# A change to a kernel

A Trainium2 kernel in Tile. Each change is traced through the code before it is run; then its result is given, and at the end why.

## The inputs

From the reference program:

~~~python
D_MODEL = 1024
BATCH = 1
SEQ = 256
DEPTH = 1
CHUNK = 64
LEFT_CHUNKS = 8
BAND = LEFT_CHUNKS + 1
N_HEADS = 16
HEAD_DIM = 64
D_ATTN = N_HEADS * HEAD_DIM
MAX_REL = 128
D_RNN = D_MODEL
N_RG_BLOCKS = 16
RG_BLOCK = D_RNN // N_RG_BLOCKS
CONV_W = 4
RG_C = 8.0
D_FF = ((8 * D_MODEL // 3 + 255) // 256) * 256
IN_COLS = 3 * D_ATTN + 2 * D_RNN + 2 * D_MODEL
EPS = 1e-6
NEG_INF = -1e30
DEPTH_2 = 2
N_A = DEPTH_2 // 2
N_B = DEPTH_2 - N_A
D_FF_2 = ((8 * D_MODEL // 3 + 127) // 128) * 128
FFN_RES_SCALE = 0.5
D_A = 2 * D_MODEL
CHUNK_2 = 128
SGU_GROUPS = 8
SGU_GROUP_DIM = D_A // SGU_GROUPS
SB_HEADS = 16
SB_HEAD_DIM = D_MODEL // SB_HEADS
SB_KV_HEADS = 4
SB_GROUP = SB_HEADS // SB_KV_HEADS
Q_BLOCK = 128
NORM_EPS = 1e-6
LN_EPS = 1e-5
_drawn_inputs = setup_inputs
def setup_inputs(seed=0):
    out = dict(first_inputs(seed))
    for name, value in second_inputs(seed + 1).items():
        if name != "x":
            out[name + "_2"] = value
    return out
def setup_inputs(seed=0):
    import zlib
    import numpy as np
    out = dict(_drawn_inputs(seed))
    spreads = {}
    factors = {'b_merge': 25.842,
     'conv_b': 3.2,
     'b_rg_r': 45.292,
     'b_rg_i': 30.01,
     'ffn_norm_2': 3.855,
     'mix_norm_2': 3.931,
     'a_ln_g_2': 32.289,
     'a_ln_b_2': 32.185,
     'a_b_s_2': 4.838,
     'kv_norm_2': 19.639,
     'final_norm_2': 8.295}
    for name, (base, spread) in spreads.items():
        noise = np.random.default_rng([zlib.crc32(name.encode()), seed]).standard_normal(out[name].shape)
        drawn = base * np.exp(spread * noise) if base else spread * noise
        out[name] = __import__('jax').numpy.asarray(drawn.astype(out[name].dtype))
    for name, factor in factors.items():
        out[name] = (out[name] * factor).astype(out[name].dtype)
    return out
~~~

## The kernel

This version passes the check below. Parts that the changes do not touch are left out, as marked.

~~~python
import numpy as np
import concourse.bacc as bacc
import concourse.bass as bass
import concourse.tile as tile
from concourse import mybir
from concourse.bass_utils import run_bass_kernel_spmd
from concourse.masks import make_identity
F32 = mybir.dt.float32
F32R = mybir.dt.float32r
BF16 = mybir.dt.bfloat16
AF = mybir.ActivationFunctionType
ALU = mybir.AluOpType
AX = mybir.AxisListType.X
PSUM = bass.MemoryType.PSUM
S = 256
D = 1024
# ... lines 17 to 22 left out
def ffn_plan(n):
    w, o = f"{n}_in", f"{n}_out"
    g = [[("K", w, kp, (0, NJ, 1, NJ + 1)) for kp in pair] for pair in ((0, 1), (2, 3))]
    for kind, i in ffn_order():
        if kind == "G":
            g.append([("A", w, i), ("A", w, NJ + i)])
        else:
            g.append([("R", o, 2 * i), ("R", o, 2 * i + 1)])
    return g
def ffn_order():
    seq, j, r = [("G", 2), ("G", 3), ("G", 4), ("R", 0)], 5, 1
    while j < NJ:
        for _ in range(2):
            if j < NJ:
                seq.append(("G", j))
                j += 1
        seq.append(("R", r))
        r += 1
    return seq + [("R", i) for i in range(r, NJ // 2)]
def kplan(w, cts):
    return [[("K", w, kp, cts) for kp in pair] for pair in ((0, 1), (2, 3))]
def aplan(w, cts):
# ... lines 45 to 50 stand in the diff
    g += aplan("w_in", range(48, 56))
    g += aplan("w_in", range(40, 48))
    g += kplan("w_in", (16, 17, 18, 19)) + kplan("w_in", (20, 21, 22, 23))
    g += aplan("w_in", (0, 8)) + rplan("rnn_out", 8)
    for j in range(1, 8):
        g += aplan("w_in", (j, 8 + j))
    g += rplan("attn_out", 8)
    g += kplan("w_o", (0, 1, 2, 3)) + kplan("w_o", (4, 5, 6, 7))
    g += ffn_plan("f0")
    g += ffn_plan("f1")
    for c in range(4):
        g += kplan("a_in", tuple(16 + 4 * c + i for i in range(4)))
    g += aplan("a_in", range(16)) + rplan("a_out", 16)
# ... lines 64 to 70 stand in the diff
PARAMS = [
    ("norm_mix_g", 8), ("conv_w", 32), ("conv_b", 8), ("b_r", 8), ("b_i", 8), ("lam", 8),
    ("b_merge", 16), ("norm_ffn_g", 8), ("final_norm_g", 8), ("ffn_norm", 32), ("mix_norm", 16),
    ("ln_g", 16), ("ln_b", 16), ("kv_norm", 8), ("final_norm", 8),
]
OFF = {}
NPAR = 0
for _n, _c in PARAMS:
    OFF[_n] = NPAR
    NPAR += _c
class Builder:
# ... lines 82 to 88 stand in the diff
        self.hl = {}
# ... lines 90 to 95 stand in the diff
        return self.wkp.tile([128, 2, 256], F32, tag="wk", name="wk")
    def acc(self):
        return self.accp.tile([128, 2, 256], F32, tag="acc", name="acc")
    def load(self, cuts=(0, 2048)):
        g = self.loads
        if g >= len(PLAN):
            return
        self.loads += 1
        t = self.rawp.tile([128, 2048], F32, tag="raw", name="raw")
        for a, b in zip(cuts, cuts[1:]):
            self.nc.sync.dma_start(t[:, a:b], self.dram["w"][g, :, a:b])
        self.raw[g] = t
    def prep(self, pieces=1):
        n = self.preps
        g, c = divmod(n, 2)
        if g >= len(PLAN):
            return
        self.preps += 1
        nc = self.nc
        raw = self.raw[g][:, c * 1024:(c + 1) * 1024]
        h = self.hlp.tile([128, 1024], F32R, tag="h", name="h")
        l = self.hlp.tile([128, 1024], F32R, tag="l", name="l")
        w = 1024 // pieces
        for i in range(pieces):
            s = slice(i * w, (i + 1) * w)
            nc.scalar.activation(h[:, s], raw[:, s], AF.Copy)
            nc.vector.tensor_tensor(l[:, s], raw[:, s], h[:, s].bitcast(F32), op=ALU.subtract)
        self.hl[n] = (h, l)
        if c == 1:
            del self.raw[g]
            if self.loads < g + 1 + NRAW:
                self.load()
    def spawn(self, gen):
        self.gens.append(gen)
    def rounds(self, n=2):
        for _ in range(n):
            keep = []
            for g in self.gens:
                try:
                    next(g)
                    keep.append(g)
                except StopIteration:
                    pass
            self.gens = keep
    def drain(self):
        while self.gens:
            self.rounds(1)
# ... lines 143 to 152 stand in the diff
            self.prep()
    def mm(self, out, lhsT, rhs, start, stop):
        self.nc.tensor.matmul(out, lhsT, rhs, start=start, stop=stop, skip_group_check=True)
    def mm3(self, out, wh, wl, xh, xl, start, stop):
        self.mm(out, wh, xh, start, False)
        self.mm(out, wh, xl, False, False)
        self.mm(out, wl, xh, False, stop)
    def pe_k(self, h, l, kp, xs, outs):
        XH, XL = xs
        order = [(kk, o) for kk in range(2) for o in range(4)]
        if kp == 3:
            order = [(kk, o) for o in range(4) for kk in range(2)]
        for kk, o in order:
            k = 2 * kp + kk
            s = slice(kk * 512 + o * 128, kk * 512 + o * 128 + 128)
            self.mm3(outs[o], h[:, s], l[:, s], XH[:, k, :], XL[:, k, :],
                     start=(k == 0 and o % 2 == 0), stop=(k == 7))
    def pe_a(self, h, l, xs, out, first):
        XH, XL = xs
        for k in range(8):
            s = slice(k * 128, k * 128 + 128)
            self.mm3(out, h[:, s], l[:, s], XH[:, k, :], XL[:, k, :], start=(first and k == 0), stop=(k == 7))
    def pe_r(self, h, l, zh, zl, accs, first, last):
        for o in range(8):
            s = slice(o * 128, o * 128 + 128)
            self.mm3(accs[o // 2][:, o % 2, :], h[:, s], l[:, s], zh, zl,
                     start=(first and o % 2 == 0), stop=last)
    def pe_nat(self, h, l, kp, xs, banks):
        XH, XL = xs
        for kk in range(2):
# ... lines 183 to 213 left out
    def rpow(self, dst, src):
        self.nc.gpsimd.tensor_tensor(dst, src, self.mhalf[:, 0:src.shape[1]], op=ALU.pow)
# ... lines 216 to 222 left out
        self.R, self.rcol = (self.Rkv, self.rckv) if kv else (self.Rt, self.rc)
# ... lines 224 to 226 left out
    def stats_b(self):
        self.bcast_mm(self.st, 1, self.rcol, False)
        self.nc.scalar.activation(self.R, self.st[:, 1, :], AF.Copy)
# ... lines 230 to 232 left out
        self.nc.vector.tensor_tensor(dst, bank, self.Rpair(), op=ALU.mult)
    def hl_split(self, src, zh, zl):
        self.nc.scalar.activation(zh, src, AF.Copy)
        self.nc.vector.tensor_tensor(zl, src, zh.bitcast(F32), op=ALU.subtract)
    def resid(self, p, bank, scale):
        if scale == 1.0:
            self.nc.vector.tensor_tensor(self.X[p], bank, self.X[p], op=ALU.add)
        else:
            self.nc.vector.scalar_tensor_tensor(self.X[p], bank, scale, self.X[p], op0=ALU.mult, op1=ALU.add)
    def setup(self):
        nc, dram = self.nc, self.dram
        self.P = self.sb("par", [128, NPAR])
        self.X = [self.sb(f"x{p}", [128, 2, 256]) for p in range(4)]
        self.XS = (self.sb("xh", [128, 8, 256], F32R), self.sb("xl", [128, 8, 256], F32R))
        self.RR = [self.sb(f"rr{i}", [128, 8, 256], F32R) for i in range(4)]
        self.SA = self.sb("sa", [128, 8 * 259])
        self.SL = {c: self.sb("s" + c, [128, 2048]) for c in "bcdfgh"}
        self.ident = self.sb("ident", [128, 128])
        self.ones = self.sb("ones", [128, 128])
        self.mhalf = self.sb("mhalf", [128, 2])
        self.Rt = self.sb("rt", [128, 256])
        self.R1 = self.sb("r1t", [128, 256])
        self.Rkv = self.sb("rkv", [128, 256])
        self.rckv = self.sb("rckv", [128, 2])
        self.v2 = self.sb("v2", [128, 2])
        self.rc = self.sb("rc", [128, 2])
# ... lines 259 to 267 stand in the diff
        self.load((0, 1024, 2048))
        self.load()
        make_identity(nc, self.ident)
# ... lines 271 to 276 stand in the diff
        return [t[:, i * w:(i + 1) * w].rearrange("p (a b) -> p a b", b=256) for i in range(n)]
    def start_k(self, kinds, outs, mids=None):
        for gi in range(2):
            self.group(kinds, lambda c, h, l, s: self.pe_k(h, l, s[2], self.XS, outs))
    def block1(self):
        nc, dram = self.nc, self.dram
        SA, SL, RR = self.SA, self.SL, self.RR
        g = lambda k: ("norm_mix_g", k)
        for p in range(4):
            self.split_h(p, self.X, g, self.XS)
            self.split_l(p, self.X, g, self.XS)
            self.prep(2 if p == 0 else 1)
        self.squares(self.X, self.sq)
        while self.preps < LA:
            self.prep()
        xr = SA.rearrange("p (a b) -> p a b", b=259)
        nc.gpsimd.memset(xr[:, :, 0:3], 0.0)
        gw = SL["h"].rearrange("p (a b) -> p a b", b=128)
        nc.gpsimd.dma_start(gw, dram["gates"])
        xc = SL["b"].rearrange("p (a b) -> p a b", b=256)
        rt = SL["c"].rearrange("p (a b) -> p a b", b=256)
        it = SL["d"].rearrange("p (a b) -> p a b", b=256)
        gr = SL["f"].rearrange("p (a b) -> p a b", b=256)
        gb = SL["g"].rearrange("p (a b) -> p a b", b=256)
        ga = SL["h"].rearrange("p (a b) -> p a b", b=256)
# ... lines 302 to 307 left out
        def a_group(dst_ev, first=None, hold=False):
            bank = self.wk()
            self.group((w, w), lambda c, h, l, s: self.pe_a(h, l, self.XS, bank[:, c, :], c == 0), mid=first,
                       end=None if hold else lambda: self.spawn(dst_ev(bank)))
# ... lines 312 to 320 left out
            def f(bank):
                self.mulR(dst[:, 2 * p:2 * p + 2, :], bank)
                yield
# ... lines 324 to 331 left out
        for cg in range(2):
            banks = [self.wk(), self.wk()]
# ... lines 334 to 338 left out
            for gi in range(2):
                self.group((("K", "w_in"),) * 2,
                           lambda c, h, l, s: self.pe_nat(h, l, s[2], self.XS, banks),
                           end=(lambda: self.spawn(v_ev())) if gi else None)
        qk = self.carve("b", 0, 2, 512)
        PT = self.carve("b", 1024, 2, 384) + self.carve("d", 1536, 1, 384) + self.carve("f", 1536, 1, 384)
        bias = self.carve("d", 0, 2, 768)
        sS = self.carve("f", 0, 4, 384)
        small = self.sb("att", [128, 4, 8])
        OH, OL = RR[2], RR[3]
        def att(j, bank, s_alloc, t_alloc):
# ... lines 350 to 364 left out
            ss = [sS[(2 * j + h) % 4] for h in range(2)]
# ... lines 366 to 371 left out
            def exps(h):
                nc.scalar.activation(ss[h][:, 0:128], ss[h][:, 0:128], AF.Exp, bias=sm[h][:, 0:1],
                                     accum_out=sm[h][:, 2:3])
                nc.scalar.activation(ss[h][:, 128:384], ss[h][:, 128:384], AF.Exp, bias=sm[h][:, 1:2],
                                     accum_out=sm[h][:, 3:4])
            def norm(h):
                nc.vector.reciprocal(sm[h][:, 4:6], sm[h][:, 2:4])
                nc.vector.tensor_scalar(ss[h][:, 0:128], ss[h][:, 0:128], sm[h][:, 4:5], None, op0=ALU.mult)
                nc.scalar.activation(ss[h][:, 128:384], ss[h][:, 128:384], AF.Copy, scale=sm[h][:, 5:6])
# ... lines 381 to 392 left out
            yield
            yield
            tps = []
            for h in range(2):
                pt = t_alloc().rearrange("p a b -> p (a b)")
                tps.append(pt)
                for c in range(3):
# ... lines 400 to 406 stand in the diff
            for kt in range(2):
                for h in range(2):
                    r = slice(64 * h, 64 * h + 64)
                    hc = slice((2 * j + h) * 64, (2 * j + h) * 64 + 64)
                    self.mm(ob[r, 0, kt * 128:256], V[:, kt, hc], pts[h][:, kt * 256:kt * 128 + 256], kt == 0, kt == 1)
            self.hl_split(ob[:, 0, :], OH[:, j, :], OL[:, j, :])
            yield
        def qk_group(j):
            pool = self.wk if j in (0, 6, 7) else self.acc
            bank = self.wk()
            self.group((w, w), lambda c, h, l, s: self.pe_a(h, l, self.XS, bank[:, c, :], c == 0),
                       end=lambda: self.spawn(att(j, bank, pool, pool)))
        qk_group(0)
        accs = [self.acc() for _ in range(4)]
        for r in range(4):
            self.group((("R", "rnn_out"),) * 2,
                       lambda c, h, l, s: self.pe_r(h, l, RR[0][:, s[2], :], RR[1][:, s[2], :], accs,
# ... lines 424 to 430 stand in the diff
        for j in range(1, 8):
            qk_group(j)
        accs2 = [self.acc() for _ in range(4)]
        MH, ML = RR[0], RR[1]
        for r in range(3):
            self.group((("R", "attn_out"),) * 2,
# ... lines 437 to 443 stand in the diff
            sl = slice(2 * p, 2 * p + 2)
            nc.vector.tensor_tensor(ML[:, sl, :], ga[:, sl, :], MH[:, sl, :].bitcast(F32), op=ALU.subtract)
        self.tail_group("attn_out", (6, 7), lambda k: (OH[:, k, :], OL[:, k, :]), accs2, merge, merge_l)
        self.drain()
        gf = lambda k: ("norm_ffn_g", k)
        for half in range(2):
            b = [self.wk(), self.wk()]
            outs = [b[0][:, 0, :], b[0][:, 1, :], b[1][:, 0, :], b[1][:, 1, :]]
# ... lines 452 to 458 stand in the diff
            for gi in range(2):
                self.group((("K", "w_o"),) * 2,
                           lambda c, h, l, s: self.pe_k(h, l, s[2], (MH, ML), outs),
                           end=fin if gi else None)
        self.squares(self.X, self.sq)
    def carve(self, c, off, n, w):
        return [self.SL[c][:, off + i * w:off + (i + 1) * w] for i in range(n)]
    def lru(self, xr, xc, rt, it, gr, gb, ga, gw):
        nc, P = self.nc, self.par
        SA, SL, RR = self.SA, self.SL, self.RR
        A2 = SA[:, 0:2048]
        def conv(k):
            nc.scalar.activation(xc[:, k, :], xr[:, k, 0:256], AF.Identity, bias=P("conv_b", k), scale=P("conv_w", k))
            for j in range(1, 4):
                nc.vector.scalar_tensor_tensor(xc[:, k, :], xr[:, k, j:j + 256], P("conv_w", 8 * j + k), xc[:, k, :],
                                               op0=ALU.mult, op1=ALU.add)
        def c_const():
            lam = P("lam", 0, 8)
            t = self.sb("lamt", [128, 4, 8])
# ... lines 478 to 480 left out
            nc.scalar.activation(u, u, AF.Exp, scale=-1.0)
            nc.vector.tensor_scalar(q, u, 2.0, None, op0=ALU.add)
# ... lines 483 to 485 left out
            nc.vector.tensor_scalar(u, q, 1.0 / 15, 1.0 / 13, op0=ALU.mult, op1=ALU.add)
            for d in (11, 9, 7, 5, 3, 1):
                nc.vector.tensor_tensor(u, u, q, op=ALU.mult)
                nc.vector.tensor_scalar(u, u, 1.0 / d, None, op0=ALU.add)
            nc.vector.tensor_tensor(u, u, s, op=ALU.mult)
            nc.vector.tensor_scalar(ng, ng, 0.0, None, op0=ALU.max)
            nc.vector.scalar_tensor_tensor(u, u, 2.0, ng, op0=ALU.mult, op1=ALU.add)
# ... lines 493 to 498 stand in the diff
            yield
            yield
        for p in range(4):
            banks = [self.acc(), self.acc()]
            for wi in range(2):
                for f in range(2):
                    self.mm(banks[wi][:, f, :], gw[:, wi * 8 + 2 * p + f, :], xc[:, 2 * p + f, :], f == 0, True)
            if p < 2:
                conv(2 * p + 4)
            yield
            for f in range(2):
                k = 2 * p + f
                nc.scalar.activation(rt[:, k, :], banks[0][:, f, :], AF.Sigmoid, bias=P("b_r", k))
            yield
            if p < 2:
                conv(2 * p + 5)
# ... lines 515 to 524 stand in the diff
            nc.scalar.activation(tt[:, k, :], rt[:, k, :], AF.Tanh, scale=self.c8[:, k:k + 1])
            if k % 2:
                yield
        for k in range(8):
            nc.scalar.activation(aa[:, k, :], rt[:, k, :], AF.Exp, scale=self.nc8[:, k:k + 1])
            if k % 2:
# ... lines 531 to 537 stand in the diff
        for i in range(2):
# ... lines 539 to 545 stand in the diff
            nc.vector.tensor_tensor_scan(hh[:, k, :], aa[:, k, :], it[:, k, :], 0.0, op0=ALU.mult, op1=ALU.add)
            if k % 2:
                sl = slice(k - 1, k + 1)
                nc.scalar.activation(gr[:, sl, :], gr[:, sl, :], AF.Gelu_apprx_tanh)
                yield
        for p in range(4):
            sl = slice(2 * p, 2 * p + 2)
            nc.vector.tensor_tensor(hh[:, sl, :], hh[:, sl, :], gr[:, sl, :], op=ALU.mult)
# ... lines 554 to 574 stand in the diff
                for i, k in enumerate(ks):
                    s = slice(o * 128, o * 128 + 128)
                    zh, zl = zf(k)
                    self.mm3(accs[p][:, o % 2, :], hl[i][0][:, s], hl[i][1][:, s], zh, zl, start=False, stop=(i == 1))
            fin(p)
            if p:
                fin_l(p - 1)
        fin_l(3)
        self.rounds(1)
        self.prep()
        self.prep()
    def ffn(self, n, fin, fin_l, stats=None, nat=False):
        nc = self.nc
        a, r = ("A", f"{n}_in"), ("R", f"{n}_out")
        HH, HL = self.RR[0], self.RR[1]
        tmp = [self.SA[:, i * 512:(i + 1) * 512].rearrange("p (a b) -> p a b", b=256) for i in range(4)]
        def ev(j, bank):
# ... lines 592 to 598 left out
            self.hl_split(t[:, 1, :], HH[:, j % 8, :], HL[:, j % 8, :])
# ... lines 600 to 607 left out
        accs = None
        for kind, i in ffn_order():
            if kind == "G":
# ... lines 611 to 613 left out
                self.group((a, a), lambda c, h, l, s: self.pe_a(h, l, self.XS, bank[:, c, :], c == 0),
                           mid={2: sa, 3: first}.get(i),
                           end=None if i == 2 else lambda: self.spawn(ev(i, bank)))
            elif i < NJ // 2 - 1:
                if accs is None:
                    accs = self.ffn_accs(nat)
                self.group((r, r), lambda c, h, l, s: (self.pe_rn if nat else self.pe_r)(
                    h, l, HH[:, s[2] % 8, :], HL[:, s[2] % 8, :], accs, not nat and s[2] == 0, False))
        zf = lambda k: (HH[:, k % 8, :], HL[:, k % 8, :])
        if nat:
            self.tail_nat(f"{n}_out", (NJ - 2, NJ - 1), zf, accs, fin)
        else:
            self.tail_group(f"{n}_out", (NJ - 2, NJ - 1), zf, accs, lambda p: fin(p, accs[p]), fin_l)
    def ffn_accs(self, nat):
        accs = [self.acc() for _ in range(4)]
        if nat:
            for b in range(4):
                t, cg = divmod(b, 2)
                for i in range(4):
                    k = 4 * cg + i
                    self.mm(accs[b][:, i // 2, (i % 2) * 128:(i % 2) * 128 + 128],
                            self.X[k // 2][:, k % 2, t * 128:(t + 1) * 128], self.ident2, i == 0, False)
        return accs
    def pe_rn(self, h, l, zh, zl, accs, first, last, banks=range(4)):
        for b in banks:
            t, cg = divmod(b, 2)
            out = accs[b].rearrange("p a b -> p (a b)")
            s, ts = slice(cg * 512, cg * 512 + 512), slice(t * 128, t * 128 + 128)
            self.mm(out, zh[:, ts], h[:, s], first, False)
            self.mm(out, zh[:, ts], l[:, s], False, False)
            self.mm(out, zl[:, ts], h[:, s], False, last)
# ... lines 645 to 652 stand in the diff
                self.pe_rn(hl[i][0], hl[i][1], *zf(k), accs, False, i == 1, (b,))
            fin(b, accs[b])
    def boundary(self, scale, g, xs=None):
        xs = xs or self.XS
        def fin(p, bank):
            self.resid(p, bank, scale)
            self.split_h(p, self.X, g, xs)
        def fin_l(p):
            self.split_l(p, self.X, g, xs)
        return fin, fin_l
    def block2(self):
        nc, dram, P = self.nc, self.dram, self.par
        SA, SL, RR = self.SA, self.SL, self.RR
        XG = self.view("c", 4)
        def fin(p, bank):
            self.resid(p, bank, 1.0)
            for f in range(2):
                k = 2 * p + f
                nc.vector.tensor_scalar(XG[p][:, f, :], self.X[p][:, f, :], P("final_norm_g", k), None, op0=ALU.mult)
            self.split_h(p, XG, lambda k: ("ffn_norm", k), self.XS)
        def fin_l(p):
            self.split_l(p, XG, lambda k: ("ffn_norm", k), self.XS)
        self.ffn("f0", fin, fin_l)
# ... lines 676 to 704 left out
        fin, fin_l = self.boundary(0.5, lambda k: ("mix_norm", k))
        self.ffn("f1", fin, fin_l, stats=(sa, sbb))
        self.squares(self.X, self.sq)
        fin, fin_l = self.boundary(1.0, lambda k: ("ffn_norm", 8 + k))
# ... lines 709 to 711 left out
        fin, fin_l = self.boundary(0.5, lambda k: ("ffn_norm", 16 + k))
# ... lines 713 to 723 left out
        fin, fin_l = self.boundary(0.5, lambda k: ("mix_norm", 8 + k))
# ... lines 725 to 729 left out
        def kv_emit(c, h, l, s):
            kp = s[2]
            XH, XL = KX
            for kk in range(2):
                k = 2 * kp + kk
                for o in range(2):
                    sl = slice(kk * 512 + o * 128, kk * 512 + o * 128 + 128)
                    self.mm3(kb[:, o, :], h[:, sl], l[:, sl], XH[:, k, :], XL[:, k, :], k == 0 and o == 0, k == 7)
                sl = slice(kk * 512 + 256, kk * 512 + 512)
                for t in range(2):
                    ts = slice(t * 128, t * 128 + 128)
                    self.mm(vb[:, t, :], XH[:, k, ts], h[:, sl], k == 0 and t == 0, False)
                    self.mm(vb[:, t, :], XH[:, k, ts], l[:, sl], False, False)
                    self.mm(vb[:, t, :], XL[:, k, ts], h[:, sl], False, k == 7)
        for gi in range(2):
            self.group((("K", "kv"),) * 2, kv_emit)
        def kv_ev(R=self.R, rcol=self.rcol):
            nc.vector.tensor_tensor(Kt, kb, R.unsqueeze(1).to_broadcast([128, 2, 256]), op=ALU.mult)
            for t in range(2):
                nc.scalar.activation(Vt[:, t, :], vb[:, t, :], AF.Copy, scale=rcol[:, t:t + 1])
            yield
        self.spawn(kv_ev())
        fin, fin_l = self.boundary(1.0, lambda k: ("ffn_norm", 24 + k))
        self.stick(Kt, Vt, fin, fin_l)
        self.squares(self.X, self.sq)
        self.gfin = SL["c"][:, 0:1024]
        nc.gpsimd.dma_start(self.gfin, dram["gfin"].partition_broadcast(128))
        self.ss = self.sb("ss", [128, 2, 2])
        self.ffn("f4", self.final_bank, None, nat=True)
        assert not self.gens
    def final_bank(self, b, bank):
# ... lines 761 to 780 stand in the diff
        vg = [SL["c"], SL["d"]]
        u = [SL["f"].rearrange("p (a b) -> p a b", b=256), SL["g"].rearrange("p (a b) -> p a b", b=256)]
        e1 = SL["h"].rearrange("p (a b) -> p a b", b=128)
        ws = SA[:, 1024:2048].rearrange("p (g t) -> p g t", t=128)
        tmp = [SA[:, i * 512:(i + 1) * 512].rearrange("p (a b) -> p a b", b=256) for i in range(2)]
        rs = SL["b"][:, 0:1024]
        bs = SL["b"][:, 1024:2048]
        st6 = self.sb("bn6", [128, 2, 4, 6])
        mv = self.sb("mv", [128, 2, 2])
        rstd = self.sb("rstd", [128, 2])
        nc.gpsimd.dma_start(ws, dram["ws"])
        nc.gpsimd.affine_select(out=ws, in_=ws, pattern=[[0, 8], [1, 128]], compare_op=ALU.is_ge, fill=0.0,
                                base=0, channel_multiplier=-1)
        def row_sums():
            nc.gpsimd.dma_start(bs, dram["bs"].partition_broadcast(128))
            wsf = ws.rearrange("p g t -> p (g t)")
            bk = [self.wk().rearrange("p a b -> p (a b)") for _ in range(2)]
            for i in range(2):
                self.mm(bk[i], self.ones, wsf[:, i * 512:(i + 1) * 512], True, True)
            for i in range(2):
                nc.scalar.activation(rs[:, i * 512:(i + 1) * 512], bk[i], AF.Copy)
# ... lines 802 to 808 left out
        def v_ev(banks, cg):
            sl = slice(cg * 512, (cg + 1) * 512)
            for t in range(2):
                nc.scalar.activation(vg[t][:, sl], banks[t].rearrange("p a b -> p (a b)"), AF.Gelu_apprx_tanh,
                                     scale=self.rcol[:, t:t + 1])
# ... lines 814 to 829 left out
        for cg in range(4):
            banks = [self.acc(), self.acc()]
            for gi in range(2):
                def mid():
                    if cg == 0 and gi == 0:
                        return
                    if cg == 1 and gi == 0:
                        self.stats_b()
                        self.spawn(row_sums())
# ... lines 839 to 869 left out
        for p in range(8):
            bank = self.wk()
            def end():
                self.spawn(u_ev(bank, p))
                if p >= 2:
                    self.spawn(mix(p - 2))
            self.group((a, a), lambda c, h, l, s: self.pe_a(h, l, self.XS, bank[:, c, :], c == 0), end=end)
        accs = [self.acc() for _ in range(4)]
        for r in range(7):
            def mid2():
                if r < 2:
                    self.spawn(mix(6 + r))
            self.group((("R", "a_out"),) * 2,
                       lambda c, h, l, s: self.pe_r(h, l, UH[s[2] // 8][:, s[2] % 8, :], UL[s[2] // 8][:, s[2] % 8, :],
                                                    accs, s[2] == 0, False), mid=mid2)
        self.drain()
        self.tail_group("a_out", (14, 15), lambda k: (UH[1][:, k % 8, :], UL[1][:, k % 8, :]), accs,
                        lambda p: fin(p, accs[p]), fin_l)
    def stick(self, Kt, Vt, fin, fin_l):
        nc = self.nc
        SL, RR = self.SL, self.RR
        q = SL["d"].rearrange("p (a b) -> p a b", b=256)
        flat = lambda t: t.rearrange("p a b -> p (a b)")
        two = lambda c: [v.rearrange("p (h c) -> p h c", h=2) for v in self.carve(c, 0, 2, 768)]
        t1, sp, ex = two("f"), two("g"), two("h")
        sh, sl = ([flat(r)[:, i * 1024:(i + 1) * 1024].rearrange("p (h c) -> p h c", h=2) for i in range(2)]
                  for r in RR[2:4])
        OH, OL = RR[0], RR[1]
# ... lines 898 to 907 stand in the diff
                self.mm(z[h][:, 256:384], Kt[r, kp, 128:256], q[r, T, 128:256], False, False)
            for h in range(2):
                self.mm(ends(z[h][:, 0:384], 3), self.identb, mask2, False, False)
# ... lines 911 to 923 stand in the diff
                for h in range(2):
                    self.mm(z[h][:, 0:256].rearrange("p (b t) -> p b t", t=128), self.nones, ends(s[:, h, :], 4),
# ... lines 926 to 940 stand in the diff
        zero = SL["b"][:, 1536:1664]
        nc.gpsimd.memset(zero, 0.0)
        for i in range(2):
# ... lines 944 to 972 stand in the diff
        self.nones = self.sb("nones", [128, 128], F32R)
        self.ident2 = self.sb("ident2", [128, 128])
        t = [self.SL["g"][:, i * 128:(i + 1) * 128] for i in range(2)]
        nc.vector.tensor_scalar(self.ident2, self.ident, 2.0, None, op0=ALU.mult)
        self.identb = self.sb("identb", [128, 128], BF16)
        self.maskb = self.sb("maskb", [128, 128], BF16)
        nc.gpsimd.memset(t[0], -1.0)
# ... lines 980 to 987 left out
def build(tc, dram):
    with tc.manual_schedule(), \
            tc.tile_pool(name="const", bufs=1) as cp, \
            tc.tile_pool(name="raw", bufs=NRAW) as rawp, \
            tc.tile_pool(name="hl", bufs=NB) as hlp, \
            tc.tile_pool(name="accp", bufs=4, space=PSUM) as accp, \
            tc.tile_pool(name="wkp", bufs=4, space=PSUM) as wkp:
        b = Builder(tc, dram, (cp, rawp, hlp, accp, wkp))
# ... lines 996 to 1000 left out
def stick_order():
    cols = []
    for T in range(8):
        kp, t = divmod(T, 4)
# ... lines 1005 to 1020 left out
    for gi, g in enumerate(PLAN):
        for ci, c in enumerate(g):
# ... lines 1023 to 1057 left out
def kernel(**inputs):
# ... lines 1059 to 1070 left out
    dram = {n: nc.dram_tensor(n, a.shape, mybir.dt.from_np(a.dtype), kind="ExternalInput").ap()
            for n, a in arrays.items()}
    dram["out"] = nc.dram_tensor("out", (S, D), F32, kind="ExternalOutput").ap()
# ... lines 1074 to 1077 left out
~~~

## The check

Each version is built for the chip and then run in the instruction-level simulator with its race detector on. The run must end, and the outputs must be finite and agree with the reference within bounds. A version can fail by a data race, a semaphore race, a deadlock, NaN or inf, wrong values, a read of memory that it has not written, or a refusal by the build. The simulator fills memory that was never written with NaN and refuses most reads of bytes that still belong to an earlier tile. Tile gives a tile its slot at its first write; tiles of one tag take their slots in the order in which the code first writes them, while other ready work may be reordered; a deadlock over slots is found when the kernel is built.

## Change 1, to the kernel above

~~~diff
--- before.py
+++ after.py
@@ -45,6 +45,7 @@
     return [[("A", w, cts[i]), ("A", w, cts[i + 1])] for i in range(0, len(cts), 2)]
 def rplan(w, n):
     return [[("R", w, i), ("R", w, i + 1)] for i in range(0, n, 2)]
+O2_ORDER = ((0, 0), (0, 1), (1, 0), (0, 2), (1, 1), (0, 3), (1, 2), (1, 3))
 def make_plan():
     g = kplan("w_in", (24, 25, 26, 27)) + aplan("w_in", range(28, 32))
     g += aplan("w_in", range(32, 40))
@@ -64,7 +65,9 @@
     g += ffn_plan("f2")
     g += ffn_plan("f3")
     g += kplan("kv", (0, 1, 2, 3))
-    g += aplan("q2", range(8)) + rplan("o2", 8)
+    g += aplan("q2", range(8))
+    o = [("K", "o2", kp, tuple(range(4 * half, 4 * half + 4))) for half, kp in O2_ORDER]
+    g += [[o[i], o[i + 1]] for i in range(0, 8, 2)]
     g += ffn_plan("f4")
     return g
 PLAN = make_plan()
@@ -82,7 +85,7 @@
     def __init__(self, tc, dram, pools):
         self.tc, self.nc, self.dram = tc, tc.nc, dram
         self.cp, self.rawp, self.hlp, self.accp, self.wkp = pools
-        self.gi = 0
+        self.ci = 0
         self.preps = 0
         self.loads = 0
         self.raw = {}
@@ -90,6 +93,14 @@
         self.gens = []
         self.R = None
         self.rcol = None
+    @property
+    def gi(self):
+        return self.ci // 2
+    def take(self):
+        h, l = self.hl.pop(self.ci)
+        spec = PLAN[self.ci // 2][self.ci % 2]
+        self.ci += 1
+        return h, l, spec
     def sb(self, name, shape, dt=F32):
         return self.cp.tile(shape, dt, tag=name, name=name)
     def wk(self):
@@ -143,10 +154,8 @@
     def group(self, kinds, emit, mid=None, end=None):
         g = self.gi
         assert tuple(c[0:2] for c in PLAN[g]) == kinds, (g, PLAN[g], kinds)
-        self.gi += 1
         for c, hook in ((0, mid), (1, end)):
-            h, l = self.hl.pop(2 * g + c)
-            emit(c, h, l, PLAN[g][c])
+            emit(c, *self.take())
             if hook:
                 hook()
             self.rounds()
@@ -259,9 +268,11 @@
         self.tiny = self.sb("tiny", [128, 1])
         self.c8 = self.sb("c8", [128, 8])
         self.nc8 = self.sb("nc8", [128, 8])
+        self.half = self.sb("half", [128, 24])
         self.sq = self.view("b", 4)
         nc.scalar.dma_start(self.P, dram["par"])
         nc.sync.dma_start(self.X[0], dram["x"][:, 0:2, :])
+        self.warm_up()
         self.load((0, 512, 1024, 2048))
         for p in range(1, 4):
             nc.scalar.dma_start(self.X[p], dram["x"][:, 2 * p:2 * p + 2, :])
@@ -271,6 +282,14 @@
         nc.gpsimd.memset(self.ones, 1.0)
         nc.gpsimd.memset(self.mhalf, -0.5)
         nc.gpsimd.memset(self.tiny, 2.0 ** -115)
+    def warm_up(self):
+        nc = self.nc
+        nc.vector.memset(self.SL["c"][:, 0:64], 0.0)
+        junk = self.SL["c"][:, 0:64].bitcast(BF16)
+        bank = self.wk()
+        for _ in range(48):
+            self.mm(bank[:, 0, 0:128], junk, junk, True, True)
+        nc.scalar.preload_act_table_set("exp_and_others")
     def view(self, c, n):
         t = self.SL[c]
         w = 2048 // n
@@ -400,7 +419,6 @@
                     self.nc.tensor.transpose(pt[:, c * 128:(c + 1) * 128], ss[h][:, c * 128:(c + 1) * 128], self.ident)
             pts = [PT[(2 * j + h) % 4] for h in range(2)]
             nc.scalar.activation(pts[0], tps[0][:, 0:384], AF.Copy)
-            yield
             nc.vector.tensor_copy(pts[1], tps[1][:, 0:384])
             yield
             ob = self.wk()
@@ -424,7 +442,8 @@
                                                     s[2] == 0, s[2] == 7))
         def yb_ev():
             for p in range(4):
-                nc.vector.tensor_tensor(gb[:, 2 * p:2 * p + 2, :], accs[p], gb[:, 2 * p:2 * p + 2, :], op=ALU.mult)
+                sl = slice(2 * p, 2 * p + 2)
+                nc.vector.scalar_tensor_tensor(gb[:, sl, :], gb[:, sl, :], 1.0, accs[p], op0=ALU.add, op1=ALU.mult)
                 if p % 2:
                     yield
         self.spawn(yb_ev())
@@ -437,7 +456,7 @@
                        lambda c, h, l, s: self.pe_r(h, l, OH[:, s[2], :], OL[:, s[2], :], accs2, s[2] == 0, False))
         def merge(p):
             sl = slice(2 * p, 2 * p + 2)
-            nc.vector.tensor_tensor(ga[:, sl, :], accs2[p], ga[:, sl, :], op=ALU.mult)
+            nc.vector.scalar_tensor_tensor(ga[:, sl, :], ga[:, sl, :], 1.0, accs2[p], op0=ALU.add, op1=ALU.mult)
             nc.vector.tensor_tensor(ga[:, sl, :], ga[:, sl, :], gb[:, sl, :], op=ALU.add)
             nc.scalar.activation(MH[:, sl, :], ga[:, sl, :], AF.Copy)
         def merge_l(p):
@@ -452,7 +471,7 @@
             def fin(b=b, half=half):
                 for i in range(2):
                     p = 2 * half + i
-                    self.resid(p, b[i], 1.0)
+                    self.resid(p, b[i], 0.5)
                     self.split_h(p, self.X, gf, self.XS)
                 for i in range(2):
                     self.split_l(2 * half + i, self.X, gf, self.XS)
@@ -493,6 +512,8 @@
             nc.vector.tensor_scalar(self.c8, u, 8.0, None, op0=ALU.mult)
             nc.vector.tensor_scalar(self.nc8, u, -8.0, None, op0=ALU.mult)
         c_const()
+        nc.vector.tensor_scalar(self.half[:, 0:8], P("b_i", 0, 8), 0.5, None, op0=ALU.mult)
+        nc.vector.tensor_scalar(self.half[:, 8:24], P("b_merge", 0, 16), 0.5, None, op0=ALU.mult)
         yield
         for k in range(4):
             conv(k)
@@ -515,10 +536,10 @@
             yield
             for f in range(2):
                 k = 2 * p + f
-                nc.scalar.activation(it[:, k, :], banks[1][:, f, :], AF.Sigmoid, bias=P("b_i", k))
+                nc.scalar.activation(it[:, k, :], banks[1][:, f, :], AF.Tanh, bias=self.half[:, k:k + 1], scale=0.5)
             yield
             sl = slice(2 * p, 2 * p + 2)
-            nc.vector.tensor_tensor(it[:, sl, :], it[:, sl, :], xc[:, sl, :], op=ALU.mult)
+            nc.vector.scalar_tensor_tensor(it[:, sl, :], it[:, sl, :], 1.0, xc[:, sl, :], op0=ALU.add, op1=ALU.mult)
         yield
         tt, aa = xc, rt
         for k in range(8):
@@ -531,7 +552,7 @@
                 yield
         for i in range(2):
             s = slice(i * 1024, (i + 1) * 1024)
-            nc.vector.tensor_tensor(A2[:, s], SL["c"][:, s], SL["c"][:, s], op=ALU.mult)
+            nc.scalar.activation(A2[:, s], SL["c"][:, s], AF.Square)
             yield
             nc.vector.scalar_tensor_tensor(SL["b"][:, s], A2[:, s], 1.0, SL["b"][:, s], op0=ALU.add, op1=ALU.mult)
             yield
@@ -539,7 +560,7 @@
             s = slice(i * 1024, (i + 1) * 1024)
             nc.scalar.activation(SL["b"][:, s], SL["b"][:, s], AF.Sqrt, bias=self.tiny)
             yield
-            nc.vector.tensor_tensor(SL["d"][:, s], SL["d"][:, s], SL["b"][:, s], op=ALU.mult)
+            nc.vector.scalar_tensor_tensor(SL["d"][:, s], SL["d"][:, s], 0.5, SL["b"][:, s], op0=ALU.mult, op1=ALU.mult)
             yield
         hh = A2.rearrange("p (a b) -> p a b", b=256)
         for k in range(8):
@@ -554,21 +575,16 @@
             yield
             self.hl_split(hh[:, sl, :], RR[0][:, sl, :], RR[1][:, sl, :])
             yield
-        while self.gi < 16:
-            yield
-        for k in range(8):
-            nc.scalar.activation(gb[:, k, :], gb[:, k, :], AF.Sigmoid, bias=P("b_merge", 8 + k))
-            if k % 2:
+        for gates, o in ((gb, 16), (ga, 8)):
+            for k in range(8):
+                nc.scalar.activation(gates[:, k, :], gates[:, k, :], AF.Tanh, bias=self.half[:, o + k:o + k + 1], scale=0.5)
                 yield
-        for k in range(8):
-            nc.scalar.activation(ga[:, k, :], ga[:, k, :], AF.Sigmoid, bias=P("b_merge", k))
-            if k % 2:
-                yield
+                if o == 8:
+                    yield
     def tail_group(self, name, ks, zf, accs, fin, fin_l):
         g = self.gi
         assert [c[:3] for c in PLAN[g]] == [("R", name, k) for k in ks], (PLAN[g], name, ks)
-        hl = [self.hl.pop(2 * g + c) for c in range(2)]
-        self.gi += 1
+        hl = [self.take()[:2] for c in range(2)]
         self.rounds(1)
         for p in range(4):
             for o in (2 * p, 2 * p + 1):
@@ -645,8 +661,7 @@
     def tail_nat(self, name, ks, zf, accs, fin):
         g = self.gi
         assert [c[:3] for c in PLAN[g]] == [("R", name, k) for k in ks]
-        hl = [self.hl.pop(2 * g + c) for c in range(2)]
-        self.gi += 1
+        hl = [self.take()[:2] for c in range(2)]
         self.rounds(1)
         for b in range(4):
             for i, k in enumerate(ks):
@@ -761,20 +776,20 @@
         nc = self.nc
         t, cg = divmod(b, 2)
         flat = bank.rearrange("p a b -> p (a b)")
-        nc.scalar.activation(self.SL["d"][:, b * 512:(b + 1) * 512], flat, AF.Square, accum_out=self.ss[:, t, cg:cg + 1])
+        part = lambda name, c: self.SL[name][:, (2 * t + c) * 512:(2 * t + c + 1) * 512]
+        s0, s1, v, r = self.ss[:, t, 0:1], self.ss[:, t, 1:2], self.v2[:, t:t + 1], self.rc[:, t:t + 1]
+        nc.scalar.activation(part("d", cg), flat, AF.Square, accum_out=s1 if cg else s0)
+        nc.vector.scalar_tensor_tensor(part("f", cg), flat, 0.5, self.gfin[:, cg * 512:(cg + 1) * 512],
+                                       op0=ALU.mult, op1=ALU.mult)
         if cg == 0:
-            self.held = flat
+            nc.vector.tensor_scalar(s0, s0, 0.25 / D, 1e-6, op0=ALU.mult, op1=ALU.add)
             return
-        v = self.v2[:, t:t + 1]
-        nc.vector.tensor_tensor(v, self.ss[:, t, 0:1], self.ss[:, t, 1:2], op=ALU.add)
-        nc.vector.tensor_scalar(v, v, 0.25 / D, 1e-6, op0=ALU.mult, op1=ALU.add)
-        self.rpow(self.rc[:, t:t + 1], v)
-        nc.vector.tensor_scalar(self.rc[:, t:t + 1], self.rc[:, t:t + 1], 0.5, None, op0=ALU.mult)
-        for c, bk in ((0, self.held), (1, flat)):
-            o = self.SL["f"][:, (2 * t + c) * 512:(2 * t + c + 1) * 512]
-            nc.vector.scalar_tensor_tensor(o, bk, self.rc[:, t:t + 1], self.gfin[:, c * 512:(c + 1) * 512],
-                                           op0=ALU.mult, op1=ALU.mult)
-            (nc.sync if c else nc.scalar).dma_start(self.dram["out"][t * 128:(t + 1) * 128, c * 512:(c + 1) * 512], o)
+        nc.vector.tensor_scalar(v, s1, 0.25 / D, s0, op0=ALU.mult, op1=ALU.add)
+        self.rpow(r, v)
+        nc.scalar.activation(part("f", 0), part("f", 0), AF.Copy, scale=r)
+        nc.vector.tensor_scalar(part("f", 1), part("f", 1), r, None, op0=ALU.mult)
+        for c in range(2):
+            nc.sync.dma_start(self.dram["out"][t * 128:(t + 1) * 128, c * 512:(c + 1) * 512], part("f", c))
     def sgu(self, fin, fin_l):
         nc, dram, P = self.nc, self.dram, self.par
         SA, SL, RR = self.SA, self.SL, self.RR
@@ -898,10 +913,12 @@
         a = ("A", "q2")
         mask2 = self.maskb.unsqueeze(1).to_broadcast([128, 2, 128])
         ends = lambda v, w: v.rearrange("p (b t) -> p b t", t=128)[:, 0:w:w - 1, :]
-        def chain(T):
+        rows = [slice(64 * h, 64 * h + 64) for h in range(2)]
+        zs = {}
+        def scores(T):
             kp, i = T // 4, T % 2
-            z = [flat(self.wk()) for _ in range(2)]
-            rows = [slice(64 * h, 64 * h + 64) for h in range(2)]
+            pool = self.acc if T % 3 == 1 else self.wk
+            z = zs[T] = [flat(pool()) for _ in range(2)]
             for h, r in enumerate(rows):
                 self.mm(z[h][:, 0:256], Kt[r, kp, 0:128], q[r, T, :], True, False)
             for h, r in enumerate(rows):
@@ -911,13 +928,15 @@
             for h in range(2):
                 nc.scalar.activation(t1[i][:, h, :], z[h][:, 0:384], AF.Abs)
             nc.scalar.activation(t1[i], t1[i], AF.Exp, scale=-1.0)
-            yield
             nc.scalar.activation(t1[i], t1[i], AF.Ln, bias=1.0)
+        def softplus(T):
+            i, z = T % 2, zs[T]
             for h in range(2):
                 nc.vector.scalar_tensor_tensor(sp[i][:, h, :], z[h][:, 0:384], 0.0, t1[i][:, h, :], op0=ALU.max, op1=ALU.add)
             nc.vector.tensor_copy(sh[i][:, :, 128:512], sp[i])
             nc.vector.tensor_tensor(sl[i][:, :, 128:512], sp[i], sh[i][:, :, 128:512].bitcast(F32), op=ALU.subtract)
-            yield
+        def sums(T):
+            i, z = T % 2, zs[T]
             for n, s in enumerate((sh[i], sl[i])):
                 for h in range(2):
                     self.mm(z[h][:, 0:384], self.ntri, s[:, h, 128:512], False, False)
@@ -926,15 +945,17 @@
                             False, n == 1)
             for h in range(2):
                 nc.scalar.activation(ex[i][:, h, :], z[h][:, 0:384], AF.Exp)
-            yield
-            yield
-            ob = z[0][:, 0:256]
+        def values(T):
+            kp, i = T // 4, T % 2
+            ob = zs[T][0][:, 0:256]
             for kt in range(2):
                 for h, r in enumerate(rows):
                     hc = slice((2 * kp + h) * 64, (2 * kp + h) * 64 + 64)
                     self.mm(ob[r, kt * 128:256], Vt[:, kt, hc], ex[i][:, h, kt * 256:kt * 128 + 256], kt == 0, kt == 1)
-            self.hl_split(ob, OH[:, T, :], OL[:, T, :])
-            yield
+            nc.scalar.activation(OH[:, T, :], ob, AF.Copy)
+        def values_l(T):
+            ob = zs.pop(T)[0][:, 0:256]
+            nc.vector.tensor_tensor(OL[:, T, :], ob, OH[:, T, :].bitcast(F32), op=ALU.subtract)
         def q_ev(bank, p):
             nc.vector.scalar_tensor_tensor(q[:, 2 * p:2 * p + 2, :], bank, 0.125, self.Rpair(), op0=ALU.mult, op1=ALU.mult)
             yield
@@ -944,29 +965,54 @@
             for t in (sh[i], sl[i]):
                 nc.vector.tensor_copy(t[:, :, 0:128], zero.unsqueeze(1).to_broadcast([128, 2, 128]))
         self.stats_a(self.wk)
-        todo = []
-        def launch():
-            if todo:
-                self.spawn(chain(todo.pop(0)))
-        for p in range(4):
-            bank = self.acc()
-            def mid():
-                if p == 0:
-                    self.stats_b()
-                    nc.scalar.preload_act_table_set("natural_log_exp_and_others")
-                launch()
-            def end():
-                self.spawn(q_ev(bank, p))
-                launch()
-                todo.extend((2 * p, 2 * p + 1))
-            self.group((a, a), lambda c, h, l, s: self.pe_a(h, l, self.XS, bank[:, c, :], c == 0), mid=mid, end=end)
-        accs = [self.acc() for _ in range(4)]
-        for r in range(3):
-            self.group((("R", "o2"),) * 2,
-                       lambda c, h, l, s: self.pe_r(h, l, OH[:, s[2], :], OL[:, s[2], :], accs, s[2] == 0, False),
-                       mid=launch, end=launch)
-        self.drain()
-        self.tail_group("o2", (6, 7), lambda k: (OH[:, k, :], OL[:, k, :]), accs, lambda p: fin(p, accs[p]), fin_l)
+        at = lambda f, T: f(T) if 0 <= T < 8 else None
+        ob = [None, None]
+        def work(slot, h, l, spec):
+            if slot < 8:
+                if slot % 2 == 0:
+                    ob[0] = self.acc()
+                out = ob[0][:, slot % 2, :]
+                for half in range(2):
+                    for k in range(4 * half, 4 * half + 4):
+                        s = slice(k * 128, k * 128 + 128)
+                        self.mm3(out, h[:, s], l[:, s], self.XS[0][:, k, :], self.XS[1][:, k, :],
+                                 start=(slot % 2 == 0 and k == 0), stop=(k == 7))
+                    yield
+                return
+            half, kp = O2_ORDER[slot - 8]
+            assert spec[:3] == ("K", "o2", kp)
+            if kp == 0:
+                wo[half] = [self.acc(), self.acc()] if half == 0 else [self.wk(), self.wk()]
+            for kk in range(2):
+                k = 2 * kp + kk
+                for o in range(4):
+                    s = slice(kk * 512 + o * 128, kk * 512 + o * 128 + 128)
+                    self.mm3(wo[half][o // 2][:, o % 2, :], h[:, s], l[:, s], OH[:, k, :], OL[:, k, :],
+                             start=(k == 0 and o % 2 == 0), stop=(k == 7))
+                yield
+        wo = [None, None]
+        for slot in range(16):
+            at(values, slot - 5)
+            at(values_l, slot - 5)
+            w = work(slot, *self.take())
+            next(w)
+            if slot == 0:
+                self.stats_b()
+                nc.scalar.preload_act_table_set("natural_log_exp_and_others")
+            at(sums, slot - 4)
+            self.prep()
+            at(softplus, slot - 3)
+            next(w)
+            at(scores, slot - 2)
+            if slot < 8 and slot % 2:
+                self.spawn(q_ev(ob[0], slot // 2))
+            if slot >= 8 and O2_ORDER[slot - 8][1] == 3:
+                half = O2_ORDER[slot - 8][0]
+                for i in range(2):
+                    fin(2 * half + i, wo[half][i])
+                for i in range(2):
+                    fin_l(2 * half + i)
+            self.rounds()
     def stick_consts(self):
         nc = self.nc
         self.ntri = self.sb("ntri", [128, 128], F32R)
~~~

### Trace

1. Hunks in order.
 - `O2_ORDER`, `make_plan`: o2 goes from R chunks to K chunks `(half, kp)`; still four groups.
 - `ci`, property `gi`, `take`: consumption counted per chunk; `group` uses it.
 - `setup`/`warm_up`: new `half` [128,24]; memset of `SL["c"][:,0:64]`, 48 matmuls into one `wk` bank, a table preload.
 - `att`: one `yield` removed between the two PT copies.
 - `yb_ev`, `merge`, w_o `fin`: (gate+1) products, residual scale 0.5.
 - `lru`: `half` written, `it` by Tanh, Square on ACT, factor 0.5, `while self.gi < 16` removed, gates by Tanh.
 - `tail_group`, `tail_nat`: `take`.
 - `final_bank`: scaling split, `held` gone.
 - `stick`: generator chains become a 16-slot pipeline over `wk` and `acc`.

2. Chunk counter. `take` pops `hl[ci]` and reads `PLAN[ci//2][ci%2]`; `group` takes 2g and 2g+1, and each tail takes two. All printed assignments to `gi` are gone, so the property without a setter is safe. Inside a first chunk `gi` now reads g instead of g+1, but the only printed reader that cared was the removed wait.

3. o2 plan. `[o[i], o[i+1]]` for i = 0,2,4,6 gives four groups, as `rplan("o2", 8)` did, so PLAN's length holds. Columns in `work` are `kk*512 + o*128`, exactly `pe_k`'s layout for K chunks, and cts `4*half..4*half+3` match `fin(2*half+i, wo[half][i])`. The host packing lines are left out; they already serve K entries with arbitrary cts.

4. Warm-up. 64 fp32 columns bitcast to BF16 give [128,128] zeros, written by the memset before the matmuls read them. The output is 128 fp32 columns of one bank. Nobody reads the bank; its accessors are PE writes only, so its slot frees after them. `SL["c"]` is rewritten later by ACT as `rt`, a dependency Tile tracks. `preload_act_table_set` is a call already used in `stick`.

5. Gate algebra. sigmoid(y) = 0.5(1+tanh(y/2)).
 - `it`: `half[:, k]` holds 0.5·b_i; (tanh+1)·xc is twice the old value, and `op0=ALU.mult` with 0.5 on `SL["d"]` restores it.
 - gb: o=16 reads `half[:,16..23]`, i.e. 0.5·`b_merge` 8..15; ga: o=8 reads 0.5·`b_merge` 0..7. Both are the old pairing.
 - `yb_ev` and `merge` both leave a factor 2, their sum is linear through w_o, and `resid(p, b[i], 0.5)` removes it.
 - Each new `scalar_tensor_tensor` has at most one PSUM input, which the Trainium skill's PSUM page requires of VectorE.
 - `half` is written in lru's first step, before any Tanh that uses it. Algebra closes.

6. Does removing `while self.gi < 16` let Tanh act on gates not yet evicted? Yields before the gates: 1 + 8 (conv) + 16 (four per p) + 1 + 4 + 4 + 4 + 4 + 4 + 8 = 54. So the first gb Tanh is in the 55th `next`, the first ga Tanh in the 63rd. `rounds()` advances two per chunk, four per group. By plan, cts 48–55 are groups 8–11 and cts 40–47 groups 12–15. lru needs `xr`, filled by groups 0–3; even a spawn at the end of group 1 (2 nexts there) reaches the 55th in group 15 and the 63rd in group 17. gb is evicted by about group 12, ga by group 16. The spawn line is left out; with the printed data flow the order holds.
 Upper end: RR[0] is needed by rnn_out from group 21 anyway (54 yields); gb needs 8 more nexts, two groups, before `yb_ev` after group 24; ga ends 16 nexts later, far ahead of `merge`.

7. Removed `att` yield. `tps` readers now both precede `ob = self.wk()`. No slot is held longer than it was.

8. Stick data order. Slot s runs values(s-5), work half, sums(s-4), prep, softplus(s-3), work half, scores(s-2), rounds.
 - q: `q_ev` for p is spawned at slot 2p+1 with its bank bound at the call, and runs in that slot's rounds; scores(2p) runs at slot 2p+2. T=0: slot 1 then 2. T=7: slot 7 then 9.
 - Kt/Vt: `kv_ev` runs in slot 0's rounds, before scores(0) at slot 2.
 - Rotation T%2: t1 is written at T+2, read at T+3, rewritten at T+4 by scores, after softplus. sh/sl: T+3, T+4, rewritten T+5. ex: T+4, T+5, rewritten T+6.
 - OH: slot 8 reads k 0,1 (values at slots 5,6); slot 9 k 2,3 (7,8); slot 11 k 4,5 (9,10); slot 13 k 6,7 (11,12). OL is written in the same calls. Closed.
 - No `yield` is left in scores, softplus, sums or values, so plain calls do execute them. `work` yields twice and `next` is called twice, so no StopIteration.

9. Stick PSUM slots. wk order: st, 0a,0b (slot 2), 2a,2b (4), 3a,3b (5), 5a,5b (7), 6a,6b (8), wo[1] pair (10).
 - 3b needs 0a: `values_l(0)` heads slot 5, before scores(3). 2a is free before scores(5): head of slot 7. 6b needs 3a: head of slot 8. wo[1] needs 5a: head of slot 10, before `next(w)`.
 acc order: ob0 (0), ob1 (2), 1a,1b (3), ob2 (4), ob3 (6), 4a,4b (6), wo[0] pair (8), 7a,7b (9).
 - 1a is free before scores(4): head of slot 6. wo[0] needs ob2 and ob3: released in rounds of slots 5 and 7. 7b needs 4a: head of slot 9.
 Every reuse follows the last reader in code order.

10. Accumulation bits. Open groups use different banks: ob, z, wo. Within wo, `k == 0 and o % 2 == 0` starts a bank once and o odd follows without start. `values` restarts z[0] only after `ex` read it; the other row half lies in other quadrants. This satisfies the zero-region rule on the Trainium skill's PSUM page.

11. `fin` at slot 13 writes XS while slots 14–15 run: those read OH/OL and wo[1], and XS's last reader is slot 7. Fine.

12. Prep in mid-slot. `self.prep()` now precedes the second half of the chunk's matmuls. If LA equalled NB, the new `h` would take the slot of the chunk still in use. LA and NB are left out. Even then ACT would wait for the second half on PE, and that half needs only h, l, XS or OH plus earlier sums, none produced after the prep, so no cycle arises from data. Prep count: 16 in the loop, equal to 8 groups of two.

13. `final_bank`. s0 = ss0·0.25/D + 1e-6, v = s1·0.25/D + s0: eps once. part f = 0.5·bank·g, then times r: equal to the old product. `part` spans (2t+c)·512 up to 2048. Vector takes an immediate plus a [128,1] pointer; ACT Copy with pointer scale already occurs in `kv_ev`. gpsimd pow touches SBUF only. Both f parts are written before their DMA. Bank readers ACT and DVE are serialised by Tile.

14. Weighing: no fault is met in the printed lines. The riskiest access is the rotation of z, ob and wo through four banks each; it is closed by `at(values_l, slot - 5)` at the head of the slot, before `work` and `scores`. Residual risk sits in the unseen LA/NB (deadlock) and lru's spawn point (values). The forecast is a pass.

Verdict before the run: it passes the check (chance of passing: 83 in 100).

### Result

The version passed the check.

## Why change 1 passed

A near version deadlocked:

~~~text
DeadlockException: Deadlock detected!
Tile raw_13599 (needed by I-13600, InstDMACopy from kernel.py::117) is waiting for a slot of tag 'raw' (without tag= or offset=, a tile's tag is its name) of pool 'raw' (bufs=3); all of that tag's slots are held by raw_13227, raw_13350, raw_13475.
Tile wk_13572 (needed by I-13579, InstMatmult from kernel.py::164) is waiting for a slot of tag 'wk' (without tag= or offset=, a tile's tag is its name) of pool 'wkp' (bufs=4); all of that tag's slots are held by wk_13429, wk_13494, wk_13495, wk_13571.
If the tiles on a line above must be live at the same time, raise bufs= for their tag or give some of them another tag.
[cut]
~~~

From that version to this one:

~~~diff
--- before.py
+++ after.py
@@ -994,4 +994,5 @@
         for slot in range(16):
             at(values, slot - 5)
+            at(values_l, slot - 5)
             w = work(slot, *self.take())
             next(w)
@@ -1002,5 +1003,4 @@
             self.prep()
             at(softplus, slot - 3)
-            at(values_l, slot - 5)
             next(w)
             at(scores, slot - 2)
~~~

The place where it could most easily have broken is slot 10. There `O2_ORDER[2]` is (1, 0), so `wo[half]` takes two `wk` tiles, and `wkp` has four, last taken by the z pairs of T=5 and T=6. The z pair of T=5 must be released first. `z[0]` of T=5 is read last by `values_l(5)`, and `at(values_l, slot - 5)` now stands before `work` and `next(w)`.

The near version ran it after `softplus`. The second `wo[1]` bank is first written at o=2, inside the first `next(w)`. The message fits: `wk_13572` waits while `wk_13429`, `wk_13494`, `wk_13495` and `wk_13571` hold the slots, likely z[0] of T=5, the pair of T=6 and the first `wo[1]` bank.

The cycle likely closes through in-order queues: `sums(6)` follows the blocked matmul on TensorE, its Exp precedes the `prep` Copy on ScalarE, and the `prep` subtract precedes `values_l(5)` on VectorE. The stuck `raw_13599` is likely the load of that `prep`. The rule, that a tile waits while every slot of its tag is held by another tile, comes from the message; the queues are in order because `tc.manual_schedule()` in `build` makes every engine issue its instructions in the order written.

On a chip. No chip run of this version is shown, and a pass in the simulator leaves that open.

The trace in hindsight. Step 9 decided it: "wo[1] needs 5a: head of slot 10, before `next(w)`" is exactly the place where the near version deadlocked, and step 14 named that line as the one that closes the risk. No step's conclusion is found false. Step 8's "OL is written in the same calls" is loose: `values` writes OH, and `values_l` writes OL in the same slot. Recounted: 54 yields in `lru` before the gates, gb Tanh at the 55th `next` and ga at the 63rd, O2 slots 8, 9, 11, 13 for half 0. Step 6 rested on the unseen spawn of `lru`, step 7 on left-out yields of `att`, and step 12 on the unseen LA and NB; the pass settles all three for the simulator. Step 9 listed the slot reuse but did not trace the queue cycle that a later `values_l` would cause.

To carry over. When a hand-ordered pipeline rotates PSUM tiles through a fixed pool, check for each first write that the last reader of the tile it displaces is issued earlier, or at least not behind work that waits on that write through the in-order queues.
